# A change to a kernel

A Trainium2 kernel in raw Bass. Each change is traced through the code before it is run; then its result is given, and at the end why.

## The inputs

From the reference program:

~~~python
D_MODEL = 1024
BATCH = 1
SEQ = 1024
DEPTH = 1
DEC_BATCH = 8
DEC_SEQ = 1
PAST_LEN = 8192
PAGE_SIZE = 128
CONV_DIM = D_MODEL // 2
CONV_W = 3
SGU_DIM = D_MODEL - CONV_DIM
SGU_GROUPS = 4
SGU_GROUP_DIM = SGU_DIM // SGU_GROUPS
CHUNK = 128
IN_DIM = 3 * CONV_DIM + 2 * SGU_DIM
PEER_HEADS = 8
N_KEYS = 128
N_EXPERTS = N_KEYS * N_KEYS
PEER_TOPK = 16
D_QUERY = 256
D_HALF = D_QUERY // 2
TOKEN_BLOCK = 128
EPS = 1e-6
kernel_name = 'hybrid_conv_sgu_peer_decode_step'
_drawn_inputs = setup_inputs
def setup_inputs(seed: int = 0) -> dict:
    key = jax.random.key(seed)
    ks = jax.random.split(key, 24)
    def nrm(k, shape, scale):
        return jax.random.normal(k, shape, jnp.float32) * scale
    return {
        'x_prompt': nrm(ks[0], (BATCH, SEQ, D_MODEL), 1.0),
        'x_sample': nrm(ks[1], (DEC_BATCH, DEC_SEQ, D_MODEL), 1.0),
        'state_conv': nrm(ks[2], (DEPTH, DEC_BATCH, CONV_W - 1, CONV_DIM), 1.0),
        'c_prompt': nrm(ks[3], (BATCH, D_MODEL), 1.0),
        'c_sample': nrm(ks[4], (DEC_BATCH, D_MODEL), 1.0),
        'w_ada': nrm(ks[5], (DEPTH, D_MODEL, 6 * D_MODEL), 0.5 * D_MODEL ** -0.5),
        'b_ada': nrm(ks[6], (DEPTH, 6 * D_MODEL), 0.01),
        'g_pre_mix': 1.0 + nrm(ks[7], (DEPTH, D_MODEL), 0.05),
        'w_in': nrm(ks[8], (DEPTH, D_MODEL, IN_DIM), D_MODEL ** -0.5),
        'conv_w': nrm(ks[9], (DEPTH, CONV_DIM, CONV_W), CONV_W ** -0.5),
        'sgu_norm_g': 1.0 + nrm(ks[10], (DEPTH, SGU_DIM), 0.05),
        'w_s': nrm(ks[11], (DEPTH, SGU_GROUPS, CHUNK, CHUNK), CHUNK ** -0.5),
        'b_s': 1.0 + nrm(ks[12], (DEPTH, SGU_GROUPS, CHUNK), 0.1),
        'w_out': nrm(ks[13], (DEPTH, D_MODEL, D_MODEL), D_MODEL ** -0.5),
        'g_post_mix': 1.0 + nrm(ks[14], (DEPTH, D_MODEL), 0.05),
        'g_pre_ffn': 1.0 + nrm(ks[15], (DEPTH, D_MODEL), 0.05),
        'w_q': nrm(ks[16], (DEPTH, D_MODEL, PEER_HEADS * D_QUERY), D_MODEL ** -0.5),
        'sub_keys': nrm(ks[17], (DEPTH, PEER_HEADS, 2, N_KEYS, D_HALF), D_HALF ** -0.5),
        'expert_u': nrm(ks[18], (DEPTH, N_EXPERTS, D_MODEL), D_MODEL ** -0.5),
        'expert_v': nrm(ks[19], (DEPTH, N_EXPERTS, D_MODEL), D_MODEL ** -0.5),
        'g_post_ffn': 1.0 + nrm(ks[20], (DEPTH, D_MODEL), 0.05),
    }
def setup_inputs(seed=0):
    import zlib
    import numpy as np
    out = dict(_drawn_inputs(seed))
    spreads = {}
    factors = {'g_post_ffn': 4.083}
    for name, (base, spread) in spreads.items():
        noise = np.random.default_rng([zlib.crc32(name.encode()), seed]).standard_normal(out[name].shape)
        drawn = base * np.exp(spread * noise) if base else spread * noise
        out[name] = __import__('jax').numpy.asarray(drawn.astype(out[name].dtype))
    for name, factor in factors.items():
        out[name] = (out[name] * factor).astype(out[name].dtype)
    return out
~~~

## The kernel

This version passes the check below. Parts that the changes do not touch are left out, as marked.

~~~python
import numpy as np
from contextlib import ExitStack
import concourse.bass as bass
from concourse import mybir
F32 = mybir.dt.float32
BF16 = mybir.dt.bfloat16
U32 = mybir.dt.uint32
ALU = mybir.AluOpType
ACT = mybir.ActivationFunctionType
AX = mybir.AxisListType.X
ds = bass.ds
P = 128
D = 1024
KD = D // P
SEQ = 1024
NS = 8
CONV = 512
CB = CONV // P
G = 4
IN_DIM = 3 * CONV + 2 * CONV
HEADS = 8
KEYS = 128
TOPK = 16
# ... lines 24 to 26 left out
NBLK = SEQ // P + 1
EPS = 1e-6
LOWEST = -3.0e38
SHIFT1, SCALE1, GATE1, SHIFT2, SCALE2, GATE2 = range(6)
class Steps:
    def __init__(self, eng, sem, base=0):
        self.eng, self.sem, self.base, self.n = eng, sem, base, 0
# ... lines 34 to 39 left out
def build(nc, t):
    scratch = {
        "mod": nc.dram_tensor("mod_rows", (9, 6, D), F32, kind="Internal").ap(),
        "x1": nc.dram_tensor("x1_rows", (NBLK * P, D), F32, kind="Internal").ap(),
        "h2": nc.dram_tensor("h2_rows", (NBLK * P, D), F32, kind="Internal").ap(),
    }
    with ExitStack() as ctx:
        ident = ctx.enter_context(nc.sbuf_tensor("ident", [P, P], F32))
        keysT = ctx.enter_context(nc.sbuf_tensor("keysT", [P, HEADS * 2, KEYS], F32))
        wide = ctx.enter_context(nc.sbuf_tensor("wide", [P, KD * IN_DIM], F32))
# ... lines 50 to 62 stand in the diff
    QUADS = 4
    Q = P // QUADS
    PER = D // HALF
    with ExitStack() as ctx:
        def sb(name, shape, dt=F32):
# ... lines 68 to 74 stand in the diff
        ada_w = [sb(f"ada_w{r}", [P, KD, HALF]) for r in range(RING)]
        ada_b = sb("ada_b", [P, CHUNKS, P])
        mod = sb("mod", [P, CHUNKS, P])
# ... lines 78 to 85 left out
        h2 = h
        before = sb("s_before", [P, 2, P])
        conv_w = sb("s_conv_w", [P, P, 3])
# ... lines 89 to 91 left out
        v_gain = sb("s_v_gain", [P, P])
# ... lines 93 to 99 left out
        ps_T = ctx.enter_context(nc.psum_tensor("ps_T", [P, HALF], F32))
        ps_wsT = ctx.enter_context(nc.psum_tensor("ps_wsT", [P, G, P], F32))
        ps_ada = [ctx.enter_context(nc.psum_tensor(f"ps_ada{r}", [P, P], F32)) for r in range(RING)]
        ps_p = ctx.enter_context(nc.psum_tensor("s_ps_p", [P, D], F32))
        ps_o = ctx.enter_context(nc.psum_tensor("s_ps_o", [P, PER, P], F32))
# ... lines 105 to 110 left out
        def sample_rows(ap, j):
            return ap[SEQ:SEQ + NS, :].rearrange("r (n j c) -> r n j c", j=QUADS, c=P)[:, :, j, :]
# ... lines 113 to 150 left out
        def _(sp):
            sp.dma_start(c_rows[0:NS, :], t["c_sample"]).then_inc(c_landed, 16)
            sp.dma_start(c_rows[NS:ROWS, :], t["c_prompt"]).then_inc(c_landed, 16)
# ... lines 154 to 159 left out
            sp.dma_start(w_in[:, :, :], t["w_in"][0].rearrange("(k p) n -> p k n", p=P)).then_inc(win_landed, 16)
            sp.dma_start(w_out[:, :, :], t["w_out"][0].rearrange("(k p) n -> p k n", p=P)).then_inc(wout_landed, 16)
            sp.wait_ge(const_done, CONSTS)
            sp.dma_start(scratch["h2"][SEQ:SEQ + P, :].rearrange("p (a c) -> p a c", c=P),
                         zero[:, :].rearrange("p (a c) -> p a c", a=1).to_broadcast([P, KD, P])).then_inc(zero_stored, 16)
# ... lines 165 to 180 left out
            for j in range(QUADS):
                sp.dma_start(sample_rows(scratch["x1"], j), x1[Q * j:Q * j + NS, :, :]).then_inc(stored, 16)
            sp.wait_ge(zero_stored, 16)
            sp.wait_ge(row_step, SAMPLE_H2)
            for j in range(QUADS):
                sp.dma_start(sample_rows(scratch["h2"], j), h2[Q * j:Q * j + NS, :, :]).then_inc(stored, 16)
# ... lines 187 to 189 left out
        def _(act):
# ... lines 191 to 194 left out
            nc.scalar.activation(c_act[0:ROWS, :], c_rows[0:ROWS, :], ACT.Silu).then_inc(silu_done, 1)
# ... lines 196 to 200 left out
            for j in range(QUADS):
# ... lines 202 to 207 left out
                act.dma_start(v_gain[all_rows, :], t["sgu_norm_g"][0:1, cols].to_broadcast([Q, P])).then_inc(loaded, 16)
                act.dma_start(w00[all_rows, :], t["w_s"][0:1, j, 0, 0:1].to_broadcast([Q, 1])).then_inc(loaded, 16)
                act.dma_start(b0[all_rows, :], t["b_s"][0:1, j, 0:1].to_broadcast([Q, 1])).then_inc(loaded, 16)
# ... lines 211 to 224 left out
            nc.scalar.activation(c_sb[:, :], ps_c, ACT.Copy).then_inc(c_copied, 1)
# ... lines 226 to 234 left out
        def _(pool):
            pool.memset(ident[:, :], 0.0).then_inc(const_done, 1)
# ... lines 237 to 320 left out
        def _(dve):
# ... lines 322 to 342 left out
            dve.tensor_tensor(row(GATE1), row(GATE1), gains[:, 1, :, :], ALU.mult).then_inc(mod_step, 1)
# ... lines 344 to 351 left out
            do(dve.scalar_tensor_tensor(out=h[:, :, :], in0=x[:, :, :], scalar=stat[:, 0, 2:3], in1=row(SCALE1),
                                        op0=ALU.mult, op1=ALU.mult))
            do(dve.tensor_tensor(h[:, :, :], h[:, :, :], row(SHIFT1), ALU.add))
            assert own.n == SAMPLE_H
            dve.wait_ge(ws_turned, 1)
            dve.tensor_copy(wsT[:, :, :], ps_wsT[:, :, :]).then_inc(ws_copied, 1)
            for r in range(4):
                dve.wait_ge(keys_turned, r + 1)
                dve.tensor_copy(keysT[:, 4 * r:4 * r + 4, :].rearrange("p a k -> p (a k)"),
# ... lines 361 to 368 left out
            do(dve.tensor_tensor(y[:, 0, :], before[:, 0, :], conv_w[:, :, 0], ALU.mult))
            do(dve.tensor_tensor(c_sb[:, :], before[:, 1, :], conv_w[:, :, 1], ALU.mult))
            do(dve.tensor_tensor(y[:, 0, :], y[:, 0, :], c_sb[:, :], ALU.add))
            do(dve.tensor_tensor(c_sb[:, :], z[:, :], conv_w[:, :, 2], ALU.mult))
# ... lines 373 to 381 left out
            do(dve.scalar_tensor_tensor(out=v_dev[:, :], in0=v_dev[:, :], scalar=gstat[:, 4:5], in1=v_gain[:, :],
# ... lines 383 to 393 left out
            do(dve.scalar_tensor_tensor(out=x1[:, :, :], in0=ps_o[:, :, :], scalar=stat[:, 1, 2:3], in1=row(GATE1),
# ... lines 395 to 398 left out
            do(dve.reciprocal(stat[:, 2, 2:3], stat[:, 2, 1:2]))
            do(dve.scalar_tensor_tensor(out=h2[:, :, :], in0=x1[:, :, :], scalar=stat[:, 2, 2:3], in1=row(SCALE2),
# ... lines 401 to 407 stand in the diff
        def sem(name):
            return ctx.enter_context(nc.semaphore(name))
# ... lines 410 to 415 left out
        gate1_b = sb("gate1_b", [P, D])
        scale2_b = sb("scale2_b", [P, D])
        shift2_b = sb("shift2_b", [P, D])
        scale1_f = sb("scale1_f", [P, KD])
        shift1_f = sb("shift1_f", [P, KD])
        conv_w = sb("conv_w_f", [P, CB, 3])
        rest = sb("rest", [P, 2 * CONV])
        v_dev, v_sq = rest[:, 0:CONV], rest[:, CONV:2 * CONV]
        v_norm = sb("v_norm", [P, CONV])
        v_gain = sb("v_gain", [P, CONV])
        c_sb, y_sb = v_dev, v_sq
        bs_row = sb("bs_row", [1, CONV])
# ... lines 428 to 432 left out
        banks = [ctx.enter_context(nc.psum_tensor(f"mix_bank{i}", [P, HALF], F32)) for i in range(2)]
        pair = [ctx.enter_context(nc.psum_tensor(f"mix_pair{i}", [P, D], F32)) for i in range(3)]
# ... lines 435 to 437 left out
        ps_v = [ps_h, banks[0]]
        ps_b = pair[0][:, 0:HALF]
# ... lines 440 to 445 stand in the diff
        const_done = sem("mconst_done")
        ssq_done = sem("ssq_done")
# ... lines 448 to 476 left out
        h2_stored = sem("h2_stored")
        state_stored = sem("state_stored")
        x1_left, h2_left = sem("x1_left"), sem("h2_left")
# ... lines 480 to 485 stand in the diff
            sp.wait_ge(x1_done, 1 + 4 * h + b + 1)
            sp.dma_start(scratch["x1"][ds(row, P), :], x1w[:, :]).then_inc(x1_stored, 16)
            sp.wait_ge(h2_done, 4 * h + b + 1)
            sp.dma_start(scratch["h2"][ds(row, P), :], h2w[:, :]).then_inc(h2_stored, 16)
            sp.wait_ge(x1_stored, 64 * h + 16 * b + 16)
            sp.sem_inc(x1_left, 1)
            sp.wait_ge(h2_stored, 64 * h + 16 * b + 16)
            sp.sem_inc(h2_left, 1)
        def load_x(sp, h, b, landed):
            sp.dma_start(x_in[b % 2][:, :], x_rows[h * HALF + b * P:h * HALF + (b + 1) * P, :]).then_inc(landed[b % 2], 16)
        @block.sync
# ... lines 497 to 511 stand in the diff
                for b in range(TB):
# ... lines 513 to 515 left out
            for h in range(PASSES):
                for b in range(TB):
                    if 4 * h + b < 2:
                        sp.wait_ge(xn_done, 1 + 4 * PASSES)
                    else:
                        sp.wait_ge(x1_done, 1 + 4 * h + b - 1)
# ... lines 522 to 527 stand in the diff
                            for c in range(CB):
                                sp.dma_start(t["new_conv_prompt"][0, 0, :, c * P:(c + 1) * P].rearrange("k p -> p k"),
                                             z[:, c, 0:2]).then_inc(state_stored, 16)
                store(sp, h, TB - 1)
            sp.wait_ge(state_stored, 16 * CB)
            sp.wait_ge(x1_stored, 16 * 8)
# ... lines 534 to 539 stand in the diff
            pool.wait_ge(u_done, 2 * G)
            pool.dma_start(w_q[:, :, :], t["w_q"][0].rearrange("(k p) n -> p k n", p=P)).then_inc(wq_landed, 16)
            pool.wait_ge(wq_landed, 16)
        @block.scalar
        def _(act):
# ... lines 545 to 551 left out
            def norms(h):
                for b in range(TB + 1):
                    if b < TB:
                        act.wait_ge(x_landed[b % 2], 32 * h + 16 * (b // 2) + 16)
                        act.wait_ge(dve_x, 1 + 4 * h + b)
# ... lines 557 to 563 stand in the diff
                                                        ps_xT[c % 2][k // 4][:, k % 4 * P:(k % 4 + 1) * P],
                                                        ACT.Identity, scale=scale1_f[:, k:k + 1],
                                                        bias=shift1_f[:, k:k + 1])
                        last.then_inc(hT_done, 1)
            norms(0)
            for h in range(PASSES):
                for b in range(TB + 1):
# ... lines 571 to 574 left out
                    if b >= 1:
                        c = b - 1
                        act.wait_ge(mixed_done, 1 + 4 * h + c + 1)
                        nc.scalar.activation(yT[:, CB:KD, c * P:(c + 1) * P],
                                             ps_mixed[:, :].rearrange("p (g n) -> p g n", g=G), ACT.Copy
                                             ).then_inc(mixed_kept, 1)
                for c in range(CB):
# ... lines 582 to 586 left out
                    nc.scalar.activation(c_sb[:, :], ps_c, ACT.Copy).then_inc(c_copied, 1)
                if h + 1 < PASSES:
                    norms(h + 1)
                for b in range(TB):
                    act.wait_ge(o_done, 4 * h + b + 1)
                    act.wait_ge(dve_o, 1 + 8 * h + 2 * b)
                    std(ps_o[b % 2][:, :], D, ossq_done, 4 * PASSES + 8 * h + 2 * b + 1, 1)
                    act.wait_ge(x1_done, 1 + 4 * h + b + 1)
                    std(x1w[:, :], D, x1ssq_done, 4 * PASSES + 8 * h + 2 * b + 2, 2)
        @block.vector
        def _(dve):
# ... lines 598 to 602 left out
            def per_group(n):
                return gstat[:, n, :].rearrange("p (g o) -> p g o", o=1).to_broadcast([P, G, P])
            def norm(h, b):
# ... lines 606 to 610 left out
                dve.wait_ge(dve_x, 1 + 4 * h + b + 1)
                dve.tensor_scalar(rows[b % 2][:, :], x_in[b % 2][:, :], stat[:, 0, 2:3], None, ALU.mult
# ... lines 613 to 619 stand in the diff
                    own = Steps(dve, dve_v, 24 * h + 6 * b)
                    own.did(dve.tensor_reduce(gstat[:, 0, :], groups(ps_v[b % 2]), AX, ALU.add))
# ... lines 622 to 635 left out
                    dve.tensor_tensor(v_norm[:, :], v_dev[:, :], v_gain[:, :], ALU.mult).then_inc(vn_done, 1)
                dve.wait_ge(tail_moved, 1 + h)
                for c in range(CB):
# ... lines 639 to 645 left out
                    own.did(dve.tensor_scalar(y_sb[:, :], z[:, c, 0:HALF], conv_w[:, c, 0:1], None, ALU.mult))
                    for k in (1, 2):
                        own.settle()
                        own.did(dve.scalar_tensor_tensor(out=y_sb[:, :], in0=z[:, c, k:k + HALF],
                                                         scalar=conv_w[:, c, k:k + 1], in1=y_sb[:, :],
# ... lines 651 to 655 left out
                if h + 1 < PASSES:
# ... lines 657 to 663 left out
                if h + 1 < PASSES:
# ... lines 665 to 667 left out
                for b in range(TB):
# ... lines 669 to 673 left out
                    dve.scalar_tensor_tensor(out=x1w[:, :], in0=ps_o[b % 2][:, :], scalar=stat[:, 1, 2:3],
                                             in1=gate1_b[:, :], op0=ALU.mult, op1=ALU.mult).then_inc(o_used, 1)
# ... lines 676 to 682 left out
                    dve.scalar_tensor_tensor(out=h2w[:, :], in0=x1w[:, :], scalar=stat[:, 2, 2:3],
                                             in1=scale2_b[:, :], op0=ALU.mult, op1=ALU.mult).then_inc(h2_scaled, 1)
                    dve.wait_ge(h2_scaled, 4 * h + b + 1)
                    dve.tensor_tensor(h2w[:, :], h2w[:, :], shift2_b[:, :], ALU.add).then_inc(h2_done, 1)
        @block.tensor
        def _(pe):
# ... lines 689 to 704 left out
            def mixed(h, b):
                pe.wait_ge(vn_done, 1 + 4 * h + b + 1)
                pe.wait_ge(mixed_kept, 1 + 4 * h + b)
                for g in range(G):
                    pe.matmul(ps_mixed[:, g * P:(g + 1) * P], v_norm[:, g * P:(g + 1) * P], wsT[:, g, :],
                              start=True, stop=False)
                    last = pe.matmul(ps_mixed[:, g * P:(g + 1) * P], ones_row[:, :],
                                     bs_row[:, g * P:(g + 1) * P], start=False, stop=True)
# ... lines 713 to 715 left out
            for h in range(PASSES):
                for b in range(TB):
# ... lines 718 to 724 left out
                    for k in range(KD):
                        last = pe.matmul(ps_v[b % 2][:, :], hT[:, k, b * P:(b + 1) * P],
                                         w_in[:, k, 3 * CONV + CONV:IN_DIM], start=(k == 0), stop=(k == KD - 1))
# ... lines 728 to 731 left out
                for c in range(CB):
                    if c >= 1:
                        pe.wait_ge(c_copied, 4 * h + c)
                    project(ps_c, CONV + c * P).then_inc(c_done, 1)
# ... lines 736 to 739 left out
                    project(ps_h, 2 * CONV + c * P).then_inc(h_done, 1)
# ... lines 741 to 743 left out
                for g in range(G):
                    if g >= 2:
                        pe.wait_ge(gated_done, 4 * h + g - 1)
                    project(ps_u[g % 2], 3 * CONV + g * P).then_inc(u_done, 1)
                pe.wait_ge(gated_done, 4 * h + 4)
                pe.wait_ge(conv_done, 4 * h + 4)
                if h + 1 < PASSES:
                    turn(h + 1, 0)
                    turn(h + 1, 1)
                for b in range(TB):
                    if b == 1 and h + 1 < PASSES:
# ... lines 755 to 758 left out
                    for n in range(2):
                        for k in range(KD):
# ... lines 761 to 767 stand in the diff
    SEARCHED = 6
    NB = SEQ // P
    WIDE = 2 * TOPK
    TILES = P // 4
    QUADS = TILES // 4
    ROUNDS = 4 * NB
    KEPT = 8
    LAST = TILES * (ROUNDS - 1)
    with ExitStack() as ctx:
        def sb(name, shape, dt=F32):
# ... lines 778 to 784 stand in the diff
        v_rows = [sb(f"v_rows{s}", [P, D]) for s in range(RING)]
        q_sb = sb("q_sb", [P, QCOLS])
# ... lines 787 to 789 left out
        top_v = sb("top_v", [P, 2, TOPK])
        top_i = sb("top_i", [P, 2, TOPK], U32)
        top_f = sb("top_f", [P, 2, TOPK])
        cand = sb("cand", [P, TOPK, TOPK])
        cand_less = sb("cand_less", [P, CAND])
        pair_v = sb("pair_v", [P, TOPK])
        pair_i = sb("pair_i", [P, TOPK], U32)
        pair_hl = sb("pair_hl", [P, 2, TOPK], U32)
        pair_f = sb("pair_f", [P, 2, TOPK])
        pick = sb("pick", [P, 2, TOPK, TOPK])
        pick_f = sb("pick_f", [P, 2, TOPK])
        count_i = sb("count_i", [P, TOPK], mybir.dt.int32)
        count = sb("count", [P, TOPK])
        expert_f = [sb(f"expert_f{i}", [P, 4, WIDE]) for i in range(2)]
        best = sb("best", [P, 2, TOPK])
        gate = [sb(f"gate{i}", [P, 2, TOPK]) for i in range(KEPT + 1)]
        gate_four = [sb(f"gate_four{i}", [P, 4, WIDE]) for i in range(2)]
        total = sb("total", [P, 2])
        inverse = sb("inverse", [P, 2])
        u_idx = [sb(f"u_idx{i}", [P, WIDE], U32) for i in range(KEPT)]
        v_idx = [sb(f"v_idx{i}", [P, TILES], U32) for i in range(KEPT)]
        s_idx = sb("s_idx", [P, 4, 2], U32)
        gateT = sb("gateT", [P, 4, 2])
        dot = sb("dot", [P, 2, WIDE])
        act_u = sb("act_u", [P, WIDE])
        weight = sb("weight", [P, 4, WIDE])
# ... lines 816 to 830 left out
        ps_x = ctx.enter_context(nc.psum_tensor("ps_x", [P, D], F32))
        ps_y = ctx.enter_context(nc.psum_tensor("ps_y", [P, D], F32))
        ps_a = ctx.enter_context(nc.psum_tensor("ps_a", [P, 4, P], F32))
        ps_b = ctx.enter_context(nc.psum_tensor("ps_b2", [P, 4, P], F32))
        ps_w = ctx.enter_context(nc.psum_tensor("ps_w", [P, 4, P], F32))
        ps_t = ctx.enter_context(nc.psum_tensor("ps_t", [P, 4, P], F32))
# ... lines 837 to 844 left out
        def found_in(n):
            if n < 0:
# ... lines 847 to 852 stand in the diff
            j = g - LAST
            if j < 0:
                return v_rows[g % RING], v_landed[g % RING], g // RING + 1
            if j % (2 * RING) < RING:
# ... lines 857 to 863 stand in the diff
        u_landed = [sem(f"u_landed{s}") for s in range(RING)]
        v_landed = [sem(f"v_landed{s}") for s in range(RING)]
# ... lines 866 to 877 left out
        head_step = sem("head_step")
        lowered = sem("lowered")
# ... lines 880 to 885 stand in the diff
        gate_four_done = sem("gate_four_done")
        sample_dots = sem("sample_dots")
# ... lines 888 to 904 left out
        block = ctx.enter_context(nc.Block())
        @block.sync
        def _(sp):
            def load_x1(b):
                if b < NB:
                    sp.dma_start(x1_in[:, :], scratch["x1"][b * P:(b + 1) * P, :]).then_inc(x1_landed, 16)
                else:
                    sp.dma_start(x1_in[0:NS, :], scratch["x1"][SEQ:SEQ + NS, :]).then_inc(x1_landed, 16)
            def rows_of(b):
                sp.wait_ge(out_done, b + 1)
# ... lines 915 to 921 stand in the diff
                if b + 1 < NB:
                    sp.wait_ge(h2_turned, 2 * b + 2)
                    sp.wait_ge(x_kept, b + 1)
                    sp.dma_start(h2_in[:, :], scratch["h2"][(b + 1) * P:(b + 2) * P, :]).then_inc(h2_landed, 16)
# ... lines 926 to 928 left out
            for m in range(2):
                for a in range(4):
                    row = SEQ + 4 * m + a
                    sp.dma_start(w_q[32 * a:32 * a + 32, m, 0:D], scratch["h2"][row:row + 1, :].to_broadcast([32, D])
# ... lines 933 to 936 left out
            sp.dma_start(t["y_sample"][:, 0, :], out_rows[0:NS, :]).then_inc(out_stored, 16)
# ... lines 938 to 942 left out
        def _(pool):
            pool.memset(eps[:, :], EPS).then_inc(const_done, 1)
            pool.iota(count_i[:, :], pattern=[[1, TOPK]], base=0, channel_multiplier=0).then_inc(const_done, 1)
# ... lines 946 to 961 left out
                pool.indirect_dma_start(home[:, :], None, t["expert_v"][0],
                                        bass.IndirectOffsetOnAxis(ap=idx, axis=0)).then_inc(landed, 16)
# ... lines 964 to 970 stand in the diff
                        if i == 0:
                            pool.wait_ge(s_idx_ready, 4)
                        gather_u(WIDE * n + i, s_idx[:, i // 2, i % 2:i % 2 + 1])
                    if n >= 1:
# ... lines 975 to 979 left out
                        gather_v(g if n < ROUNDS or i < TILES // 2 else g + NS, v_idx[(n - 1) % KEPT][:, m:m + 1])
                        if n == ROUNDS and i == TILES // 2 - 1:
                            for e in range(NS):
                                gather_v(g + 1 + e, s_idx[:, e // 2, e % 2:e % 2 + 1])
        @block.scalar
        def _(act):
            act.dma_start(gate2_b[:, :], scratch["mod"][NS:NS + 1, GATE2, :].to_broadcast([P, D])).then_inc(gains_landed, 16)
            act.wait_ge(const_done, 6)
            act.dma_start(gate2_s[0:NS, :], scratch["mod"][0:NS, GATE2, :]).then_inc(gains_landed, 16)
            act.dma_start(gain2[:, :], t["g_post_ffn"][0:1, :].to_broadcast([P, D])).then_inc(gains_landed, 16)
            def turn(blk):
                for n, ps in enumerate((ps_a, ps_b)):
                    act.wait_ge(h2_turned, 2 * blk + n + 1)
                    nc.scalar.activation(h2T[:, 4 * n:4 * n + 4, :], ps[:, :, :], ACT.Copy).then_inc(h2T_done, 1)
            def keep_x(blk):
                act.wait_ge(h2_landed, 16 * blk + 16)
                if blk:
                    act.wait_ge(dots_done, WIDE * 4 * blk)
                nc.scalar.activation(ps_x[:, :], h2_in[:, :], ACT.Copy).then_inc(x_kept, 1)
            def keep_head(hd):
                if hd % HEADS == 0 and hd:
                    turn(hd // HEADS)
                act.wait_ge(q_done, hd + 1)
                nc.scalar.activation(q_sb[:, :], flat_a[:, 0:QCOLS], ACT.Copy).then_inc(q_copied, 1)
                act.wait_ge(qT_done, hd + 1)
                nc.scalar.activation(qT_sb[:, :], flat_b[:, 0:QCOLS], ACT.Copy).then_inc(qT_copied, 1)
                act.wait_ge(s_done, hd + 1)
                if hd:
                    act.wait_ge(head_step, CHAIN * (hd - 1) + SEARCHED)
                nc.scalar.activation(s_sb[:, :, :].rearrange("p a b -> p (a b)"), flat_a[:, 0:QCOLS], ACT.Copy
                                     ).then_inc(s_copied, 1)
            def picked(n):
                if n < ROUNDS:
                    act.wait_ge(head_step, CHAIN * 2 * (n + 1))
# ... lines 1014 to 1019 stand in the diff
            def keep_picked(n):
                act.wait_ge(picked_turned, n + 1)
                if KEPT <= n < ROUNDS:
                    act.wait_ge(v_used, QUADS * (n - KEPT + 1))
                for a in range(4):
                    rows = slice(32 * a, 32 * a + 32)
                    dst = v_idx[n % KEPT][rows, :] if n < ROUNDS else s_idx[rows, n - ROUNDS, :]
                    tiles = TILES if n < ROUNDS else 2
                    last = nc.scalar.activation(dst, ps_expert[rows, a:a + 4 * (tiles - 1) + 1:4], ACT.Copy)
                    if n >= ROUNDS:
                        last = nc.scalar.activation(gateT[rows, n - ROUNDS, :], ps_gate[rows, a:a + 5:4], ACT.Copy)
                last.then_inc(v_idx_ready if n < ROUNDS else s_idx_ready, 1)
            def gelu(n):
                act.wait_ge(dots_done, WIDE * (n + 1))
# ... lines 1034 to 1036 left out
            def keep_weight(n):
# ... lines 1038 to 1040 left out
                for a in range(4):
                    src = ps_weight[32 * a:32 * a + 32, a:P:4].rearrange("p (j r) -> p j r", j=4)
                    last = nc.scalar.activation(diagonal(spread[n % 2], 4, QUADS, a), src, ACT.Copy)
                last.then_inc(spread_done, 1)
            def normalise(ps, b, rows):
# ... lines 1046 to 1048 left out
                nc.scalar.activation(out_rows[rows, :], ps[rows, :], ACT.Copy).then_inc(y_kept, 1)
# ... lines 1050 to 1054 left out
                                     ).then_inc(y_std, 1)
            keep_x(0)
# ... lines 1057 to 1062 stand in the diff
                    gelu(n - 1)
                for found in found_in(n - 1):
                    exponentials(found)
                if n % 4 == 0 and 4 <= n < ROUNDS:
                    keep_x(n // 4)
                if n % 4 == 1 and n >= 5:
                    normalise(ps_y, n // 4 - 1, slice(0, P))
                if n >= 1:
                    keep_weight(n - 1)
                for found in found_in(n - 1):
                    keep_picked(found)
# ... lines 1074 to 1082 stand in the diff
            for a in range(4):
                last = nc.scalar.activation(diagonal(spread_s, 4, 2, a), weight_s[32 * a:32 * a + 32, :, :], ACT.Copy)
            last.then_inc(sample_spread, 1)
            normalise(ps_x, NB - 1, slice(0, NS))
            normalise(ps_y, NB, slice(0, P))
        @block.vector
        def _(dve):
            dve.wait_ge(gains_landed, 16 * 3)
            dve.tensor_tensor(gate2_b[:, :], gate2_b[:, :], gain2[:, :], ALU.mult).then_inc(gate2_done, 1)
            dve.tensor_tensor(gate2_s[0:NS, :], gate2_s[0:NS, :], gain2[0:NS, :], ALU.mult).then_inc(gate2_done, 1)
# ... lines 1093 to 1095 left out
            def retrieve(hd):
                h, n = hd % 2, hd // 2
                own = Steps(dve, head_step, CHAIN * hd)
                dve.wait_ge(s_copied, hd + 1)
                if h == 0 and n >= 2:
                    dve.wait_ge(picked_turned, n - 1)
                    dve.wait_ge(u_idx_ready, min(n - 1, ROUNDS))
# ... lines 1103 to 1116 left out
                own.did(dve.tensor_tensor(
                    cand[:, :, :], top_v[:, 0, :].rearrange("p (a o) -> p a o", o=1).to_broadcast([P, TOPK, TOPK]),
                    top_v[:, 1:2, :].to_broadcast([P, TOPK, TOPK]), ALU.add))
# ... lines 1120 to 1153 left out
                own.did(dve.scalar_tensor_tensor(out=expert_f[n % 2][:, :, h * TOPK:(h + 1) * TOPK],
                                                 in0=pick_f[:, 0:1, :].to_broadcast([P, 4, TOPK]), scalar=float(KEYS),
                                                 in1=pick_f[:, 1:2, :].to_broadcast([P, 4, TOPK]),
                                                 op0=ALU.mult, op1=ALU.add))
                own.settle()
                assert own.n == CHAIN, own.n
            def lower(n):
                dve.tensor_tensor(gate[n % (KEPT + 1)][:, :, :], best[:, :, :], best[:, :, 0:1].to_broadcast([P, 2, TOPK]),
                                  ALU.subtract).then_inc(lowered, 1)
                dve.wait_ge(lowered, n + 1)
            def soften(n):
                own = Steps(dve, soft_step, 3 * n)
                kept = gate[n % (KEPT + 1)][:, :, :]
# ... lines 1167 to 1171 left out
                own.did(dve.tensor_tensor(kept, kept, inverse[:, :].rearrange("p (h o) -> p h o", o=1).to_broadcast(
                    [P, 2, TOPK]), ALU.mult))
                own.settle()
                if n >= ROUNDS:
                    dve.wait_ge(picked_turned, n - 1)
                    flat = kept.rearrange("p h k -> p (h k)").rearrange("p (o k) -> p o k", o=1)
                    dve.tensor_copy(gate_four[n % 2][:, :, :], flat.to_broadcast([P, 4, WIDE])).then_inc(gate_four_done, 1)
# ... lines 1179 to 1182 left out
            def weigh(n):
# ... lines 1184 to 1186 left out
                flat = gate[n % (KEPT + 1)][:, :, :].rearrange("p h k -> p (h k)").rearrange("p (o k) -> p o k", o=1)
                dve.tensor_tensor(weight[:, :, :],
                                  act_u[:, :].rearrange("p (o k) -> p o k", o=1).to_broadcast([P, 4, WIDE]),
                                  flat.to_broadcast([P, 4, WIDE]), ALU.mult).then_inc(weight_done, 1)
# ... lines 1191 to 1199 left out
            def search(hd):
                retrieve(hd)
                if hd % 2:
                    lower(hd // 2)
            search(0)
            search(1)
            for n in range(ROUNDS):
                if n % 4 == 0:
# ... lines 1208 to 1213 stand in the diff
                        emit(n // 4 - 1, slice(0, P), gate2_b)
                    if k == 2:
                        for found in found_in(n - 1):
                            soften(found)
                    if k in places:
                        search(heads[places.index(k)])
                weigh(n)
            dve.wait_ge(xs_landed, 16 * NS)
            for e in range(NS):
                product(WIDE * ROUNDS + e, w_q[:, e % 2, 0:D], dot_s[:, e // 2, e % 2:e % 2 + 1], sample_dots)
# ... lines 1224 to 1226 left out
            emit(NB - 1, slice(0, NS), gate2_s)
            emit(NB, slice(0, P), gate2_b)
        @block.tensor
        def _(pe):
            def turn(blk):
                rows = h2_in if blk < NB else h2_s
                pe.wait_ge(*((h2_landed, 16 * blk + 16) if blk < NB else (hs_landed, 16)))
                for n, ps in enumerate((ps_a, ps_b)):
                    if blk:
                        pe.wait_ge(s_copied if n == 0 else qT_copied, HEADS * blk)
                    for k in range(4):
                        last = pe.transpose(ps[:, k, :], rows[:, (4 * n + k) * P:(4 * n + k + 1) * P], ident[:, :])
                    last.then_inc(h2_turned, 1)
            def queries(hd):
                blk, h = hd // HEADS, hd % HEADS
# ... lines 1242 to 1244 left out
                if hd:
                    pe.wait_ge(s_copied, hd)
                for k in range(KD):
                    last = pe.matmul(flat_a[:, 0:QCOLS], h2T[:, k, :], w_q[:, k, h * QCOLS:(h + 1) * QCOLS],
                                     start=(k == 0), stop=(k == KD - 1))
                last.then_inc(q_done, 1)
            def turn_queries(hd):
                pe.wait_ge(q_copied, hd + 1)
                for p in range(2):
                    last = pe.transpose(flat_b[:, p * P:(p + 1) * P], q_sb[:, p * P:(p + 1) * P], ident[:, :])
                last.then_inc(qT_done, 1)
            def scores(hd):
                h = hd % HEADS
                pe.wait_ge(qT_copied, hd + 1)
                for p in range(2):
                    last = pe.matmul(flat_a[:, p * P:(p + 1) * P], qT_sb[:, p * P:(p + 1) * P], keysT[:, 2 * h + p, :],
                                     start=True, stop=True)
                last.then_inc(s_done, 1)
            def turn_picked(n):
                pe.wait_ge(head_step, CHAIN * 2 * (n + 1))
# ... lines 1265 to 1359 left out
~~~

## The check

Each version is built for the chip and then run in the instruction-level simulator with its race detector on. The run must end, and the outputs must be finite and agree with the reference within bounds. A version can fail by a data race, a semaphore race, a deadlock, NaN or inf, wrong values, a read of memory that it has not written, or a refusal by the build. The simulator fills memory that was never written with NaN and refuses most reads of bytes that still belong to an earlier tile.

## Change 1, to the kernel above

~~~diff
--- before.py
+++ after.py
@@ -50,13 +50,15 @@
         w_in = wide[:, :].rearrange("p (k n) -> p k n", k=KD)
         w_q = wide[:, 0:KD * HEADS * QCOLS].rearrange("p (k n) -> p k n", k=KD)
         spare = [wide[:, a:a + D] for a in range(KD * HEADS * QCOLS, KD * IN_DIM, D)]
+        h2_in = ctx.enter_context(nc.sbuf_tensor("h2_in", [P, D], F32))
+        h2_landed = ctx.enter_context(nc.semaphore("h2_landed"))
         with ExitStack() as weights:
             w_out = weights.enter_context(nc.sbuf_tensor("w_out", [P, KD, D], F32))
             wsT = weights.enter_context(nc.sbuf_tensor("wsT", [P, G, P], F32))
-            condition(nc, t, scratch, ident, w_in, w_out, wsT, keysT)
-            mix_prompt(nc, t, scratch, ident, w_in, w_out, wsT, w_q)
-        peer(nc, t, scratch, ident, w_q, spare, keysT)
-def condition(nc, t, scratch, ident, w_in, w_out, wsT, keysT):
+            condition(nc, t, scratch, ident, w_in, w_out, wsT, keysT, h2_in)
+            mix_prompt(nc, t, scratch, ident, w_in, w_out, wsT, w_q, h2_in, h2_landed)
+        peer(nc, t, scratch, ident, w_q, spare, keysT, h2_in, h2_landed)
+def condition(nc, t, scratch, ident, w_in, w_out, wsT, keysT, c_rows):
     ROWS = NS + 1
     CHUNKS = 6 * D // HALF
     RING = 3
@@ -68,7 +70,6 @@
             return ctx.enter_context(nc.sbuf_tensor(name, shape, dt))
         def sem(name):
             return ctx.enter_context(nc.semaphore(name))
-        c_rows = sb("c_rows", [P, D])
         c_act = sb("c_act", [P, D])
         key_rows = [c_rows, c_act]
         cT = sb("cT", [P, KD, Q])
@@ -401,7 +402,7 @@
                                         op0=ALU.mult, op1=ALU.mult))
             do(dve.tensor_tensor(h2[:, :, :], h2[:, :, :], row(SHIFT2), ALU.add))
             assert own.n == SAMPLE_H2
-def mix_prompt(nc, t, scratch, ident, w_in, w_out, wsT, w_q):
+def mix_prompt(nc, t, scratch, ident, w_in, w_out, wsT, w_q, h2_in, h2_landed):
     with ExitStack() as ctx:
         def sb(name, shape, dt=F32):
             return ctx.enter_context(nc.sbuf_tensor(name, shape, dt))
@@ -440,6 +441,7 @@
         ps_u = [pair[1][:, 0:HALF], pair[1][:, HALF:D]]
         ps_o = [pair[0], pair[2]]
         wq_landed = sem("wq_landed")
+        feature_landed = sem("feature_landed")
         mods_landed = sem("mods_landed")
         x_landed = [sem(f"x_landed{i}") for i in range(2)]
         xr_landed = [sem(f"xr_landed{i}") for i in range(2)]
@@ -480,6 +482,7 @@
         act_own = sem("act_own")
         block = ctx.enter_context(nc.Block())
         x_rows = t["x_prompt"][0]
+        mod = scratch["mod"]
         PASSES = SEQ // HALF
         def store(sp, h, b):
             row = h * HALF + b * P
@@ -497,15 +500,9 @@
         def _(sp):
             load_x(sp, 0, 0, x_landed)
             load_x(sp, 0, 1, x_landed)
-            mod = scratch["mod"]
             with nc.allow_non_contiguous_dma("feature-major vectors"):
-                sp.dma_start(scale1_f[:, :], mod[NS, SCALE1, :].rearrange("(k p) -> p k", p=P)).then_inc(mods_landed, 16)
-                sp.dma_start(shift1_f[:, :], mod[NS, SHIFT1, :].rearrange("(k p) -> p k", p=P)).then_inc(mods_landed, 16)
-                sp.dma_start(conv_w[:, :, :], t["conv_w"][0].rearrange("(c p) k -> p c k", p=P)).then_inc(mods_landed, 16)
-            for dst, n in ((gate1_b, GATE1), (scale2_b, SCALE2), (shift2_b, SHIFT2)):
-                sp.dma_start(dst[:, :], mod[NS:NS + 1, n, :].to_broadcast([P, D])).then_inc(mods_landed, 16)
-            sp.dma_start(v_gain[:, :], t["sgu_norm_g"][0:1, :].to_broadcast([P, CONV])).then_inc(mods_landed, 16)
-            sp.dma_start(bs_row[:, :], t["b_s"].rearrange("a g t -> a (g t)")).then_inc(mods_landed, 16)
+                sp.dma_start(scale1_f[:, :], mod[NS, SCALE1, :].rearrange("(k p) -> p k", p=P)).then_inc(feature_landed, 16)
+                sp.dma_start(shift1_f[:, :], mod[NS, SHIFT1, :].rearrange("(k p) -> p k", p=P)).then_inc(feature_landed, 16)
             for primed in (x1_left, h2_left):
                 sp.sem_inc(primed, 1)
             for h in range(PASSES):
@@ -522,6 +519,9 @@
                     load_x(sp, h, b, xr_landed)
                     if b >= 1:
                         store(sp, h, b - 1)
+                    if h == PASSES - 1 and b == 0:
+                        sp.wait_ge(h2_stored, 16)
+                        sp.dma_start(h2_in[:, :], scratch["h2"][0:P, :]).then_inc(h2_landed, 16)
                     if h == PASSES - 1 and b == 2:
                         sp.wait_ge(tail_moved, 1 + PASSES)
                         with nc.allow_non_contiguous_dma("conv state, feature-major"):
@@ -534,6 +534,11 @@
             sp.wait_ge(h2_stored, 16 * 8)
         @block.gpsimd
         def _(pool):
+            pool.dma_start(v_gain[:, :], t["sgu_norm_g"][0:1, :].to_broadcast([P, CONV])).then_inc(mods_landed, 16)
+            pool.dma_start(bs_row[:, :], t["b_s"].rearrange("a g t -> a (g t)")).then_inc(mods_landed, 16)
+            pool.dma_start(conv_w[:, :, :], t["conv_w"][0].rearrange("(c p) k -> p c k", p=P)).then_inc(mods_landed, 16)
+            for dst, n in ((gate1_b, GATE1), (scale2_b, SCALE2), (shift2_b, SHIFT2)):
+                pool.dma_start(dst[:, :], mod[NS:NS + 1, n, :].to_broadcast([P, D])).then_inc(mods_landed, 16)
             pool.memset(ones_row[:, :], 1.0).then_inc(const_done, 1)
             pool.memset(eps[:, :], EPS).then_inc(const_done, 1)
             pool.memset(z[:, :, 0:2], 0.0).then_inc(const_done, 1)
@@ -557,7 +562,7 @@
                         std(x_in[b % 2][:, :], D, ssq_done, 4 * h + b + 1, 0)
                     if b >= 1:
                         c = b - 1
-                        act.wait_ge(mods_landed, 16 * 8)
+                        act.wait_ge(feature_landed, 16 * 2)
                         act.wait_ge(xT_done, 4 * h + c + 1)
                         for k in range(KD):
                             last = nc.scalar.activation(hT[:, k, c * P:(c + 1) * P],
@@ -613,7 +618,7 @@
                                   ).then_inc(xn_done, 1)
             for b in range(TB):
                 norm(0, b)
-            dve.wait_ge(mods_landed, 16 * 8)
+            dve.wait_ge(mods_landed, 16 * 6)
             for h in range(PASSES):
                 for b in range(TB):
                     dve.wait_ge(v_done, 4 * h + b + 1)
@@ -761,7 +766,7 @@
                             last = pe.matmul(ps_o[b % 2][:, n * HALF:(n + 1) * HALF], yT[:, k, b * P:(b + 1) * P],
                                              w_out[:, k, n * HALF:(n + 1) * HALF], start=(k == 0), stop=(k == KD - 1))
                     last.then_inc(o_done, 1)
-def peer(nc, t, scratch, ident, w_q, spare, keysT):
+def peer(nc, t, scratch, ident, w_q, spare, keysT, h2_in, h2_landed):
     RING = 8
     CAND = TOPK * TOPK
     CHAIN = 28
@@ -778,7 +783,6 @@
             return ctx.enter_context(nc.sbuf_tensor(name, shape, dt))
         def sem(name):
             return ctx.enter_context(nc.semaphore(name))
-        h2_in = sb("h2_in", [P, D])
         h2_s = sb("h2_s", [P, D])
         h2T = sb("h2T", [P, KD, P])
         u_rows = spare + [sb(f"u_rows{s}", [P, D]) for s in range(len(spare), RING)]
@@ -847,6 +851,8 @@
                 return (0,)
             return [hd // 2 for hd in heads_of(n) if hd % 2]
         def heads_of(n):
+            if n < 3:
+                return (range(2, 3), range(3, 6), range(6, 8))[n]
             first = 2 * n + 2 + max(0, n - 20)
             return range(min(first, HEADS * (NB + 1)), min(first + (2 if n < 20 else 3), HEADS * (NB + 1)))
         def v_place(g):
@@ -857,7 +863,6 @@
                 return v_rows[j % RING], v_landed[j % RING], LAST // RING + j // (2 * RING) + 1
             return u_rows[j % RING], u_landed[j % RING], (WIDE * ROUNDS + NS) // RING + j // (2 * RING) + 1
         gains_landed = sem("p_gains_landed")
-        h2_landed = sem("h2_landed")
         hs_landed = sem("hs_landed")
         x1_landed = sem("x1_landed")
         xs_landed = sem("xs_landed")
@@ -880,6 +885,7 @@
         soft_step = sem("soft_step")
         exp_done = sem("exp_done")
         picked_turned = sem("picked_turned")
+        u_half_ready = sem("u_half_ready")
         u_idx_ready = sem("u_idx_ready")
         v_idx_ready = sem("v_idx_ready")
         s_idx_ready = sem("s_idx_ready")
@@ -915,7 +921,6 @@
                 sp.dma_start(t["y_prompt"][0, b * P:(b + 1) * P, :], out_rows[:, :]).then_inc(out_stored, 16)
                 if b + 1 < NB - 1:
                     load_x1(b + 1)
-            sp.dma_start(h2_in[:, :], scratch["h2"][0:P, :]).then_inc(h2_landed, 16)
             load_x1(0)
             sp.dma_start(h2_s[:, :], scratch["h2"][NB * P:(NB + 1) * P, :]).then_inc(hs_landed, 16)
             for b in range(NB):
@@ -964,7 +969,9 @@
             for n in range(ROUNDS + 1):
                 for i in range(WIDE):
                     if n < ROUNDS:
-                        if i == 0:
+                        if n < 2 and i == 0:
+                            pool.wait_ge(u_half_ready, n + 1)
+                        if i == (TOPK if n < 2 else 0):
                             pool.wait_ge(u_idx_ready, n + 1)
                         gather_u(WIDE * n + i, u_idx[n % KEPT][:, i:i + 1])
                     elif i < NS:
@@ -1014,6 +1021,10 @@
                     if n >= KEPT:
                         act.wait_ge(dots_done, WIDE * (n - KEPT + 1))
                     nc.scalar.activation(u_idx[n % KEPT][:, :], expert_f[n % 2][:, 0, :], ACT.Copy).then_inc(u_idx_ready, 1)
+            def picked_half(n):
+                act.wait_ge(head_step, CHAIN * (2 * n + 1))
+                nc.scalar.activation(u_idx[n % KEPT][:, 0:TOPK], expert_f[n % 2][:, 0, 0:TOPK], ACT.Copy
+                                     ).then_inc(u_half_ready, 1)
             def exponentials(n):
                 act.wait_ge(lowered, n + 1)
                 nc.scalar.activation(gate[n % (KEPT + 1)][:, :, :], gate[n % (KEPT + 1)][:, :, :], ACT.Exp).then_inc(exp_done, 1)
@@ -1057,6 +1068,7 @@
             turn(0)
             for hd in range(2):
                 keep_head(hd)
+            picked_half(0)
             picked(0)
             for n in range(ROUNDS + 1):
                 if n >= 1:
@@ -1074,9 +1086,14 @@
                 if n < ROUNDS:
                     for hd in heads_of(n):
                         keep_head(hd)
+                        if hd == 3:
+                            picked(1)
                     nc.scalar.activation(warm[:, :], eps[:, :], ACT.Gelu)
+                    if n == 0:
+                        picked_half(1)
                     for found in found_in(n):
-                        picked(found)
+                        if found > 1:
+                            picked(found)
             act.wait_ge(sample_dots, NS)
             nc.scalar.activation(act_s[:, :, :], dot_s[:, :, :], ACT.Gelu).then_inc(sample_gelu, 1)
             act.wait_ge(sample_weight, 1)
@@ -1208,6 +1225,8 @@
                     dve.wait_ge(x_kept, n // 4 + 1)
                 heads = list(heads_of(n))
                 places = (6, 14, 22) if len(heads) == 3 else (10, 19)[:len(heads)]
+                if n == 1:
+                    places = (0, 11, 21)
                 for k in range(WIDE):
                     product(WIDE * n + k, ps_x[:, :], dot[:, n % 2, k:k + 1], dots_done)
                     if n % 4 == 1 and n >= 5 and k == 5:
~~~

### Trace

1. Hunks in order.
   - `h2_in` and `h2_landed` move to `build`. `condition` receives `h2_in` as `c_rows`, replacing its own buffer of the same shape.
   - `mix_prompt` gains `feature_landed` and a hoisted `mod`. Six of eight constant loads move from `sp` to `pool`, on `mods_landed`.
   - `sp` loads `h2_in` at h=1, b=0.
   - The ACT wait becomes `feature_landed` 32 and the DVE wait becomes `mods_landed` 96.
   - `peer` drops its own `h2_in`, `h2_landed` and first load.
   - `heads_of` is special for n<3.
   - `u_half_ready` and `picked_half` are new. Pool's index waits split for n<2.
   - ACT issues `picked(1)` after head 3. DVE places for n=1 become (0, 11, 21).

2. `c_rows` as `h2_in`: both are [P, D] F32, so total space does not grow by it. `h2_in` now stays live through `mix_prompt`, which adds 4096 bytes per partition there; that total cannot be formed because allocations are left out. In `mix_prompt` the only new toucher of `h2_in` is the load at h=1, b=0, and `condition`'s uses belong to the earlier phase.

3. Is the early h2 load ordered after the store of block 0? `store` waits `h2_stored, 64*h+16*b+16` after every store. `store(sp, h, TB - 1)` ends pass 0, so by h=1, b=0 the count 64 has been awaited in full. The added `sp.wait_ge(h2_stored, 16)` therefore passes with rows 0..127 landed. `peer` waits `h2_landed` 16 for block 0 and 32 for block 1, and one load per block still feeds it. This closes.

4. Constant loads: pool now issues v_gain, bs_row, conv_w, gate1_b, scale2_b and shift2_b, six increments of 16, total 96. DVE waits 96. The two feature loads total 32 and ACT waits 32. Each wait is for the full sum, so partial engine completions cannot satisfy it. PE reads `bs_row` only after `vn_done`, which DVE raises after its 96. `conv_w` leaves the `allow_non_contiguous_dma` block, but its last dimension k is three adjacent elements in DRAM, so no single-element last-dimension run appears. No dtype or PSUM rule is touched.

5. `heads_of` by hand. Before: n=0 gave 2,3; n=1 gave 4,5; n=2 gave 6,7. After: n=0 gives 2; n=1 gives 3,4,5; n=2 gives 6,7. For n=3, first = 8, so no head is lost or repeated. `found_in` follows: before, found_in(0)=[1], found_in(1)=[2]. After, found_in(0)=[], found_in(1)=[1,2], found_in(2)=[3].

6. Can the new order stop? Round 0 on DVE: places `(10,)`, search(2) at k=10. ACT `picked_half(1)` waits head_step 28*3=84, met by that search. Pool gathers 0..15 need `u_half_ready` 1, and 16..31 need `u_idx_ready` 1, both issued before ACT's loop. Round 1: product 32 needs half 2; search(3) at k=0 needs `s_copied` 4, which ACT gives after `gelu(0)` and `keep_weight(0)`. `picked(1)` then waits 112, met by search(3), and frees pool at i=16. retrieve(4) needs `picked_turned` 1 and `u_idx_ready` 1. The printed lines show no cycle; PE's round loop is left out.

7. Does `picked` overwrite indices that pool is reading? `picked_half(0)` writes `u_idx[0][:, 0:TOPK]` and raises `u_half_ready`. Pool then passes `pool.wait_ge(u_half_ready, n + 1)` and issues `gather_u(i, u_idx[0][:, i:i + 1])` for i=0..15. Next on ACT, `picked(0)` waits head_step 56 and runs `nc.scalar.activation(u_idx[n % KEPT][:, :], expert_f[n % 2][:, 0, :], ACT.Copy)`, all 32 columns, 0..15 among them.

8. What could order that write after the gathers? Its only wait that applies is head_step 56, raised by DVE's search(1). search(0) and search(1) both run before the DVE round loop and before any product, so no gather completion feeds them. The guard `if n >= KEPT: act.wait_ge(dots_done, ...)`, which protects slot reuse, is skipped for n=0 and n=1. Pool's wait for `u_idx_ready` at i=16 orders later gathers after the write but says nothing about gathers 0..15 before it. The Trainium skill's overview states that engines run independently and synchronise only through semaphores. The values rewritten are equal, but the read and the write of the same bytes remain unordered. `picked(1)` repeats this on `u_idx[1]`: its 112 follows product 32, hence gather 32, while gathers 33..47 stay free.

9. Gate 1 under the new `found_in`: is it softened before use? DVE runs `soften(found)` for found_in(n-1) at k==2. In round 1 found_in(0) is empty, so soften(1) moves to round 2. `weigh(1)` closes round 1 and reads `gate[1]`, which then holds at best `lower(1)`'s differences from the best score or their exponentials: no normalisation. Before, soften(1) ran in round 1. Lines 1184 to 1186 of `weigh` are left out; no wait there could bring forward a soften that the same DVE stream issues later. The weights of round 1 would be wrong.

10. The same shift exposes another pair. ACT in round 2 runs `gelu(1)` and then `exponentials(1)`, which waits only `lowered` 2, already raised in round 1, and rewrites `gate[1]` in place. DVE's `weigh(1)` reads `gate[1]` then, and nothing printed makes `exponentials(1)` wait for `weight_done`. A second unordered pair exists.

11. Weighing: step 8's unordered read and write of `u_idx[0]` stands on every schedule and occurs before the first dot products are complete. Step 10's pair and step 9's wrong weights come in rounds 1 and 2. With the race detector on, the index buffer is expected to be met first, so a data race is forecast; wrong values would follow if the detector missed both.

Verdict before the run: it fails with a data race (chance of passing: 4 in 100).

### Result

The version failed with a data race.

~~~text
RaceCondition: Single-core race (core 0)
WRITE(u_idx0) without proper synchronization with prior op READ(u_idx0) that updates u_landed0 to 16, but this WRITE only waited on u_landed0 >= 0.
Prior Instruction I-2206 :  PL DMACopy out=[dt.float32@wide_set+16384:[[20480, 128], [1, 1024]]] in=[dt.float32@in_expert_u_dram_set:[[1024, 16384], [1, 1024]], dt.uint32@u_idx0_set:[[32, 128], [1, 1]], R[Pool_last_index_2204]] queue=qPoolDynamic mode=Copy oob_is_err=True cce_op=AluOpType.bypass single_packet=False ant_dge_precooked=False  update:S[u_landed0]+=16
Current Instruction I-10570 : ACT Activation wait:S[head_step]>=56 out=[dt.uint32@u_idx0_set:[[32, 128], [1, 32]]] in=[dt.float32@expert_f0_set:[[128, 128], [1, 32]], 0, 1, 0] func=ActivationFunctionType.Copy  update:S[u_idx_ready]++1
~~~

## Trying a fix

Steps 7 and 8 found it: I-2206 is a Pool gather reading `u_idx0`, I-10570 is `picked(0)` writing 32 columns after `head_step` 56. The second copy must spare the first sixteen, for `picked(1)` too. Steps 9 and 10 hold, so gate 1 is also repaired.

~~~diff
--- before.py
+++ after.py
@@ -1021,5 +1021,7 @@
                     if n >= KEPT:
                         act.wait_ge(dots_done, WIDE * (n - KEPT + 1))
-                    nc.scalar.activation(u_idx[n % KEPT][:, :], expert_f[n % 2][:, 0, :], ACT.Copy).then_inc(u_idx_ready, 1)
+                    first = TOPK if n < 2 else 0
+                    nc.scalar.activation(u_idx[n % KEPT][:, first:WIDE], expert_f[n % 2][:, 0, first:WIDE], ACT.Copy
+                                         ).then_inc(u_idx_ready, 1)
             def picked_half(n):
                 act.wait_ge(head_step, CHAIN * (2 * n + 1))
@@ -1075,5 +1077,6 @@
                     gelu(n - 1)
                 for found in found_in(n - 1):
-                    exponentials(found)
+                    if found != 1:
+                        exponentials(found)
                 if n % 4 == 0 and 4 <= n < ROUNDS:
                     keep_x(n // 4)
@@ -1089,4 +1092,5 @@
                         if hd == 3:
                             picked(1)
+                            exponentials(1)
                     nc.scalar.activation(warm[:, :], eps[:, :], ACT.Gelu)
                     if n == 0:
@@ -1233,6 +1237,7 @@
                         emit(n // 4 - 1, slice(0, P), gate2_b)
                     if k == 2:
-                        for found in found_in(n - 1):
-                            soften(found)
+                        for found in ((1,) if n == 1 else found_in(n - 1)):
+                            if n == 1 or found != 1:
+                                soften(found)
                     if k in places:
                         search(heads[places.index(k)])
~~~

Each half of `u_idx[0]` and `u_idx[1]` is now written once before its gathers. `exponentials(1)` follows head 3 on ACT, needing only search(3) at k=0; `soften(1)` follows at k=2, before `weigh(1)`. Calls stay in numeric order, so the semaphore counts hold. The remaining risk is PE's left-out order for `turn_picked`, now paired for 1 and 2, and the left-out waits of `soften`; later three-head rounds already have such pairs, so a pass is likely. Chance of passing: 82 in 100.

The patched version passed the check.

The pass confirms the four edits together: no race, deadlock or wrong value, and so the left-out PE order allows the pair 1 and 2. It does not prove the gate edits alone; the patched version was not run on a chip. It cures the fault and keeps both half fills and the new head order. In the cause, "must spare" is too strong: a wait until the sixteen gathers of the first half have finished would also order the copy, though here `exponentials(0)` would have to come before that wait on ACT, or the run would hang.

## Why change 1 failed

The rule broken here is that an engine's write must be ordered after an earlier DMA's read of the same bytes. Before the change one copy filled the slot, and Pool waited `u_idx_ready` at i == 0, before any gather of that round. By the code, search(1) writes only `expert_f` columns 16 to 31, so columns 0 to 15 get equal values and this pair alone should not alter results on a chip (not run).

The trace in hindsight. The forecast before the first run, a data race, was right. Steps 7 and 8 decided it and hold. The failing run shows the pair on `u_idx[0]`; its twin on `u_idx[1]`, the unsoftened `gate[1]` of step 9 and the `exponentials(1)` pair of step 10 follow from the code and were not reached. The patched version has none of them: `exponentials(1)` and `soften(1)` come in round 1, before `weigh(1)`. Steps 2 and 6 rested partly on left-out lines; the patched version keeps the moved `h2_in`, so its space fits.

To carry over. When a buffer fill is split so that a consumer can start early, check that the later fill writes only the remaining columns, or waits until the reads of the first part have finished, even where it would rewrite equal values.
